# A change to a kernel

A Trainium2 kernel in Tile. Each change is traced through the code before it is run; then its result is given, and at the end why.

## The inputs

From the reference program:

~~~python
D_MODEL = 2048
BATCH = 1
SEQ = 256
DEPTH = 2
GRID_W = 64
CTX_LEN = 256
EXPAND = 2
D_INNER = EXPAND * D_MODEL
A_WIDTH = D_INNER // 2
H_A = 8
DV_A = A_WIDTH // H_A
DK_A = DV_A // 2
QK_WIDTH = H_A * DK_A
B_WIDTH = D_INNER - A_WIDTH
G_B = 8
GB_DIM = B_WIDTH // G_B
EVEN_IN = 2 * QK_WIDTH + 2 * A_WIDTH + 2 * B_WIDTH
C_WIDTH = D_INNER
ODD_IN = 4 * C_WIDTH
CONV_W = 3
CHUNK = 128
ROPE_BASE = 10000.0
EPS = 1e-6
N_EVEN = (DEPTH + 1) // 2
N_ODD = DEPTH // 2
kernel_name = "hybrid_retnet_fnet_shortconv_prefix_dit"
_drawn_inputs = setup_inputs
def setup_inputs(seed: int = 0) -> dict:
    key = jax.random.key(seed)
    ks = jax.random.split(key, 15)
    def nrm(k, shape, scale):
        return jax.random.normal(k, shape, jnp.float32) * scale
    base = jnp.asarray(np.log(-np.log1p(-2.0 ** (-5.0 - np.arange(H_A)))), jnp.float32)
    return {
        'x': nrm(ks[0], (BATCH, SEQ, D_MODEL), 1.0),
        'c': nrm(ks[1], (BATCH, D_MODEL), 1.0),
        'ctx': nrm(ks[2], (BATCH, CTX_LEN, D_MODEL), 1.0),
        'c_ctx': nrm(ks[3], (D_MODEL,), 1.0),
        'ada_w': nrm(ks[4], (DEPTH, D_MODEL, 3 * D_MODEL), 0.5 * D_MODEL ** -0.5),
        'ada_b': nrm(ks[5], (DEPTH, 3 * D_MODEL), 0.02),
        'norm_w': 1.0 + nrm(ks[6], (DEPTH, D_MODEL), 0.02),
        'ev_w_in': nrm(ks[7], (N_EVEN, D_MODEL, EVEN_IN), D_MODEL ** -0.5),
        'ret_decay_logit': base[None, None, :] + nrm(ks[8], (N_EVEN, 2, H_A), 0.1),
        'fno_w': nrm(ks[9], (N_EVEN, G_B, GB_DIM, GB_DIM), GB_DIM ** -0.5),
        'ev_w_out': nrm(ks[10], (N_EVEN, D_INNER, D_MODEL), D_INNER ** -0.5),
        'od_w_in': nrm(ks[11], (N_ODD, D_MODEL, ODD_IN), D_MODEL ** -0.5),
        'conv_w': nrm(ks[12], (N_ODD, CONV_W, C_WIDTH), CONV_W ** -0.5),
        'od_w_out': nrm(ks[13], (N_ODD, C_WIDTH, D_MODEL), C_WIDTH ** -0.5),
        'final_norm_w': 1.0 + nrm(ks[14], (D_MODEL,), 0.02),
    }
def setup_inputs(seed=0):
    import zlib
    import numpy as np
    out = dict(_drawn_inputs(seed))
    spreads = {}
    factors = {'norm_w': 4.967, 'final_norm_w': 2.785}
    for name, (base, spread) in spreads.items():
        noise = np.random.default_rng([zlib.crc32(name.encode()), seed]).standard_normal(out[name].shape)
        drawn = base * np.exp(spread * noise) if base else spread * noise
        out[name] = __import__('jax').numpy.asarray(drawn.astype(out[name].dtype))
    for name, factor in factors.items():
        out[name] = (out[name] * factor).astype(out[name].dtype)
    return out
~~~

## The kernel

This version passes the check below. Parts that the changes do not touch are left out, as marked.

~~~python
from contextlib import ExitStack
import numpy as np
import concourse.bass as bass
from concourse import mybir
F32 = mybir.dt.float32
F32R = mybir.dt.float32r
AF = mybir.ActivationFunctionType
ALU = mybir.AluOpType
AX = mybir.AxisListType
D = 2048
T = 256
H = 8
DK = 128
P = 128
EPS = 1e-6
C_C, C_CC, C_AB0, C_NW0, C_ABG, C_NW1, C_FNW, C_LOG, C_CV = 0, 16, 32, 64, 80, 144, 160, 176, 192
N_COLS = 288
K_D, K_CK, K_SK, K_CQ, K_SQ, K_SEL = 0, 512, 768, 1024, 1280, 1536
N_CST = 1538
def body(tc, a, out):
    nc = tc.nc
    es = ExitStack()
    with es:
# ... lines 24 to 32 stand in the diff
            nc.tensor.matmul(o, l, r, start=start, stop=stop, skip_group_check=True)
        def sub(o, x, hi):
            nc.vector.tensor_tensor(o, x, hi.bitcast(F32), op=ALU.subtract)
        def mul(o, x, y):
            nc.vector.tensor_tensor(o, x, y, op=ALU.mult)
# ... lines 38 to 44 stand in the diff
        nc.vector.memset(eps[:], EPS)
        gv = const.tile([P, 64], F32, name="gv")
        mods = const.tile([P, 64], F32, name="mods")
        lg = const.tile([P, 48], F32, name="lg")
        sc32 = const.tile([P, 16, 32], F32, name="sc32")
        def load_raw(src):
            raw = wp.tile([P, 2048], F32, tag="raw", name="raw")
            nc.sync.dma_start(raw[:], src)
            return raw
        def split_w(raw):
            parts = []
            for hf in range(2):
                sl = raw[:, hf * 1024:(hf + 1) * 1024]
                hi = wp.tile([P, 1024], F32R, tag="whi", name="whi")
                lo = wp.tile([P, 1024], F32R, tag="wlo", name="wlo")
                nc.scalar.copy(hi[:], sl)
# ... lines 61 to 70 stand in the diff
                raw = load_raw(wd[i0 + kt])
                bg()
                for hf, (hi, lo) in enumerate(split_w(raw)):
                    for k4 in range(4):
                        kc = kt * 8 + hf * 4 + k4
                        fst, lst = kc == 0, kc == nkt * 8 - 1
                        for t, st in zip(ps, streams):
                            x = st[kc // 2]
                            for m in range(2):
# ... lines 80 to 85 stand in the diff
            for kt in range(4):
                raw = load_raw(wd[i0 + kt])
                bg()
                for hf, (hi, lo) in enumerate(split_w(raw)):
                    for k2 in range(2):
                        kc = kt * 4 + hf * 2 + k2
                        fst, lst = kc == 0, kc == 15
                        wh, wl = hi[:, k2 * 512:k2 * 512 + 512], lo[:, k2 * 512:k2 * 512 + 512]
                        for t, st in zip(ps, streams):
                            x = st[kc // 2]
                            for m in range(2):
                                xh = x[:, kc % 2, m * 128:m * 128 + 128]
                                xl = x[:, kc % 2, 256 + m * 128:256 + m * 128 + 128]
# ... lines 99 to 104 stand in the diff
            nc.scalar.copy(r[:], t[:, :, 256:512])
            s = pool.tile([P, 2, 256], F32, tag=name, bufs=bufs, name=name)
            add(s[:], t[:, :, 0:256], r[:])
            return s
        def rstd_bc(pool, ps_sum, n):
            r = pool.tile([P, 256], F32, tag="rstd", bufs=2, name="rstd")
            nc.scalar.activation(r[:], ps_sum, AF.Sqrt, bias=eps[:], scale=1.0 / n)
            nc.vector.reciprocal(r[:], r[:])
            return r
        def modulate(pool, dst, x, col, shift, rs):
            t = pool.tile([P, 256], F32, tag="modt", bufs=3, name="modt")
            nc.vector.scalar_tensor_tensor(t[:], x, col, rs[:], op0=ALU.mult, op1=ALU.mult)
            nc.scalar.activation(dst[:, 0:256], t[:], AF.Identity, bias=shift)
            nc.vector.scalar_tensor_tensor(dst[:, 256:512], t[:], shift, dst[:, 0:256].bitcast(F32),
                                           op0=ALU.add, op1=ALU.subtract)
        def split_act(dst, y):
            nc.scalar.copy(dst[:, :, 0:256], y)
            sub(dst[:, :, 256:512], y, dst[:, :, 0:256])
        hx = [act_tile(f"hx{e}", f"hx{e}") for e in range(8)]
        hc = [act_tile(f"c{e}", f"hc{e}") for e in range(8)]
# ... lines 125 to 202 stand in the diff
                raw = load_raw(a["adaT"][j])
                nc.vector.tensor_tensor_reduce(out=raw[:], in0=raw[:], in1=scb[:], scale=1.0, scalar=0.0,
                                               op0=ALU.mult, op1=ALU.add, accum_out=gv[:, j:j + 1])
            return f
        tasks.extend(mk_task(j) for j in range(64))
        nc.scalar.activation(lg[:, 0:16], cols[:, C_LOG:C_LOG + 16], AF.Exp)
        nc.vector.tensor_scalar(lg[:, 16:32], lg[:, 0:16], 256.0 * -1.0, None, op0=ALU.mult)
        nc.vector.tensor_scalar(lg[:, 32:48], lg[:, 0:16], -1.0, None, op0=ALU.mult)
        tabD = cst[:, K_D:K_D + 512]
        def masks(h):
            m = rp.tile([P, 4, 256], F32, tag="m4", bufs=2, name="mask")
            t1 = rp.tile([P, 512], F32, tag="t2", bufs=5, name="mt")
            t2 = rp.tile([P, 512], F32, tag="t2", bufs=5, name="mt")
            mx = m[:, 0:2, :].rearrange("p a b -> p (a b)")
            mc = m[:, 2:4, :].rearrange("p a b -> p (a b)")
            nc.vector.tensor_scalar(t1[:], tabD, 0.0, lg[:, 32 + h:33 + h], op0=ALU.max, op1=ALU.mult)
            nc.vector.tensor_scalar(t2[:], tabD, 0.0, lg[:, 8 + h:9 + h], op0=ALU.min, op1=ALU.mult)
            add(t1[:], t1[:], t2[:])
            nc.scalar.activation(mx, t1[:], AF.Exp)
            nc.scalar.activation(t2[:], tabD, AF.Exp, scale=lg[:, 32 + h:33 + h], bias=lg[:, 16 + h:17 + h])
            nc.scalar.activation(mc, tabD, AF.Exp, scale=lg[:, 8 + h:9 + h], bias=lg[:, 24 + h:25 + h])
            add(mc, mc, t2[:])
            return m
        def rope(t, tag, cc, ss):
            sw = rp.tile([P, 2, 256], F32, tag="t2", bufs=5, name="sw")
            nc.scalar.copy(sw[0:64, :, :], t[64:128, :, :])
            nc.scalar.copy(sw[64:128, :, :], t[0:64, :, :])
            o = rp.tile([P, 2, 256], F32, tag=tag, bufs=1, name=tag)
            mul(o[:], t, cst[:, cc:cc + 256].unsqueeze(1).to_broadcast([P, 2, 256]))
# ... lines 232 to 264 stand in the diff
            nc.scalar.activation(g[:], s[:], AF.Silu)
            return g
        w0 = a["w0"]
# ... lines 268 to 296 stand in the diff
            for hh in range(2):
# ... lines 298 to 365 stand in the diff
                            c0 = cs * 256 + d * 128
                            zh_, zl_ = zh[:, c, c0:c0 + 128], zl[:, c, c0:c0 + 128]
                            ph_, pl_ = ph[:, c, cs * 256:cs * 256 + 256], pl[:, c, cs * 256:cs * 256 + 256]
                            mm(o, zh_, ph_, n == 0, False)
# ... lines 370 to 379 stand in the diff
        add(mods[:], gv[:], cols[:, C_ABG:C_ABG + 64])
        nc.vector.scalar_tensor_tensor(mods[:, 16:32], mods[:, 16:32], 1.0, cols[:, C_NW1:C_NW1 + 16],
                                       op0=ALU.add, op1=ALU.mult)
        l1 = es.enter_context(tc.tile_pool(name="l1", bufs=1))
        x1 = [l1.tile([P, 2, 256], F32, name=f"x1_{b}") for b in range(8)]
        def residual(t, b, gcol, xin, dst, acc):
            s = lr(l1, t)
            sq = l1.tile([P, 2, 256], F32, tag="t2", bufs=5, name="sq")
            for m in range(2):
                nc.vector.scalar_tensor_tensor(dst[:, m, :], s[:, m, :], mods[:, gcol + 2 * b + m:gcol + 2 * b + m + 1],
                                               xin[:, m, :], op0=ALU.mult, op1=ALU.add)
            if b == 0:
                nc.scalar.square(acc[:], dst[:])
            else:
                nc.scalar.square(sq[:], dst[:])
                add(acc[:], acc[:], sq[:])
        def total(acc):
            ps = psum("tot")
            mm(ps[:, 0, 0:256], ones[:], acc[:, 0, :], True, False)
# ... lines 399 to 410 stand in the diff
            modulate(l1, h1[kc // 2][:, kc % 2, :], x1[kc // 2][:, kc % 2, :], mods[:, 16 + kc:17 + kc],
                     mods[:, 32 + kc:33 + kc], rs1)
        w1 = a["w1"]
        y1 = []
        for b in range(16):
            tcg, = group_t(w1, b * 8, 2, [h1])
            scg = lr(l1, tcg, "scg", 2)
            txt, = group_t(w1, b * 8 + 2, 2, [h1])
            z = lr(l1, txt, "z", 2)
            mul(z[:], z[:], scg[:])
            cv = l1.tile([P, 2, 256], F32, tag="cv", bufs=2, name="cv")
            for m in range(2):
                w = [cols[:, C_CV + j * 32 + 2 * b + m:C_CV + j * 32 + 2 * b + m + 1] for j in range(3)]
                z4 = z[:, m, :].rearrange("p (r w) -> p r w", w=64)
                c4 = cv[:, m, :].rearrange("p (r w) -> p r w", w=64)
                nc.vector.tensor_scalar(cv[:, m, :], z[:, m, :], w[1], None, op0=ALU.mult)
                nc.vector.scalar_tensor_tensor(c4[:, :, 1:64], z4[:, :, 0:63], w[0], c4[:, :, 1:64],
                                               op0=ALU.mult, op1=ALU.add)
                nc.vector.scalar_tensor_tensor(c4[:, :, 0:63], z4[:, :, 1:64], w[2], c4[:, :, 0:63],
                                               op0=ALU.mult, op1=ALU.add)
            tbg, = group_t(w1, b * 8 + 4, 2, [h1])
            sbg = lr(l1, tbg)
            mul(cv[:], cv[:], sbg[:])
            tg, = group_t(w1, b * 8 + 6, 2, [h1])
            sg = silu_lr(l1, tg, "t2", 5)
            mul(cv[:], cv[:], sg[:])
            y1.append(act_tile(f"a{b}" if b < 8 else f"c{b - 8}", f"y1_{b}"))
            split_act(y1[b], cv[:])
        acc1 = l1.tile([P, 2, 256], F32, tag="acc", name="acc1")
        for b in range(8):
            t, = group_t(a["w1o"], 4 * b, 4, [y1])
            residual(t, b, 48, x1[b], x1[b], acc1)
        rs2 = total(acc1)
        for b in range(8):
            o = l1.tile([P, 2, 256], F32, tag="t2", bufs=5, name="fo")
            for m in range(2):
                nc.vector.scalar_tensor_tensor(o[:, m, :], x1[b][:, m, :], cols[:, C_FNW + 2 * b + m:C_FNW + 2 * b + m + 1],
                                               rs2[:], op0=ALU.mult, op1=ALU.mult)
            nc.sync.dma_start(out[:, 2 * b:2 * b + 2, :], o[:])
def _tile_t(w):
    k = w.shape[0] // 1024
    return w.reshape(k, 8, P, 256).transpose(0, 2, 1, 3).reshape(k, P, 2048)
def _tile_n(w):
    return w.reshape(4, 4, P, 512).transpose(0, 2, 1, 3).reshape(4, P, 2048)
def _col(v):
    return v.reshape(-1, P).T
def _layout(i):
    f = {n: np.asarray(v) for n, v in i.items()}
    ada, w0, w1 = f["ada_w"], f["ev_w_in"][0], f["od_w_in"][0]
    ab = f["ada_b"]
    a = {}
    a["xT"] = f["x"][0].T.reshape(16, P, T).transpose(1, 0, 2)
    a["ctxT"] = f["ctx"][0].T.reshape(16, P, T).transpose(1, 0, 2)
    conv = np.concatenate([_col(f["conv_w"][0, j]) for j in range(3)], axis=1)
    a["cols"] = np.concatenate([
        _col(f["c"][0]), _col(f["c_ctx"]), _col(ab[0, D:2 * D]), _col(ab[0, 0:D]), _col(f["norm_w"][0]),
        _col(ab[0, 2 * D:]), _col(ab[1, D:2 * D]), _col(ab[1, 0:D]), _col(ab[1, 2 * D:]),
        _col(f["norm_w"][1]), _col(f["final_norm_w"]),
        np.broadcast_to(f["ret_decay_logit"][0].reshape(1, 16), (P, 16)), conv], axis=1)
    a["cb"] = np.broadcast_to(f["c"][0][None, :], (P, D))
    s = np.stack([ada[0][:, D:2 * D], ada[0][:, 0:D]])
    s = s.reshape(2, 4, 4, P, 8, 256).transpose(4, 1, 3, 2, 0, 5)
    a["ada0"] = s.reshape(32, P, 2048)
    g = np.concatenate([ada[0][:, 2 * D:].T, ada[1][:, D:2 * D].T, ada[1][:, 0:D].T, ada[1][:, 2 * D:].T])
    a["adaT"] = g.reshape(64, P, D)
    qo, ko, vo, gao, uo, gbo = 0, 1024, 2048, 4096, 6144, 8192
    st = np.concatenate([w0[:, ko:ko + 256], w0[:, qo:qo + 256], w0[:, vo:vo + 512]], axis=1)
    a["w0s"] = st.reshape(8, 2, P, 1024).transpose(0, 2, 1, 3).reshape(8, P, 2048)
    ts = []
    for pr in range(4):
        if pr:
            ts.append(_tile_t(w0[:, ko + 256 * pr:ko + 256 * pr + 256]))
            ts.append(_tile_t(w0[:, qo + 256 * pr:qo + 256 * pr + 256]))
            ts.append(_tile_n(w0[:, vo + 512 * pr:vo + 512 * pr + 512]))
        for hh in range(2):
            o = gao + 512 * pr + 256 * hh
            ts.append(_tile_t(w0[:, o:o + 256]))
    for gp in range(4):
        ts.append(_tile_n(w0[:, uo + 512 * gp:uo + 512 * gp + 512]))
        for gg in range(2):
            o = gbo + 512 * gp + 256 * gg
            ts.append(_tile_t(w0[:, o:o + 256]))
    a["w0"] = np.concatenate(ts)
    a["w0o"] = np.concatenate([_tile_t(f["ev_w_out"][0][:, 256 * b:256 * b + 256]) for b in range(8)])
    ts = []
    for b in range(16):
        for part in (1, 2, 0, 3):
            ts.append(_tile_t(w1[:, part * 4096 + 256 * b:part * 4096 + 256 * b + 256]))
    a["w1"] = np.concatenate(ts)
    a["w1o"] = np.concatenate([_tile_t(f["od_w_out"][0][:, 256 * b:256 * b + 256]) for b in range(8)])
    a["fno"] = f["fno_w"][0].reshape(8, 2, P, 256).transpose(0, 2, 1, 3)
# ... lines 502 to 507 left out
    cs, sn = np.cos(ang).T.astype(np.float32), np.sin(ang).T.astype(np.float32)
    ck = np.concatenate([cs, cs])
# ... lines 510 to 514 left out
    a["cst"] = np.concatenate([dd.transpose(1, 0, 2).reshape(P, 512), ck, sk, ck * ks, sk * ks, sel], axis=1)
    l = np.arange(256)
    th = 2 * np.pi * ((l[:, None] * l[None, :]) % 256) / 256
    dft = np.concatenate([np.cos(th) / 16, np.sin(th) / 16], axis=1).astype(np.float32)
    a["dft"] = dft.reshape(2, P, 512).transpose(1, 0, 2)
    return {n: np.ascontiguousarray(v, dtype=np.float32) for n, v in a.items()}
def kernel(**inputs):
# ... lines 522 to 532 left out
    return np.ascontiguousarray(o.transpose(1, 0, 2).reshape(D, T).T)[None]
~~~

## The check

Each version is built for the chip and then run in the instruction-level simulator with its race detector on. The run must end, and the outputs must be finite and agree with the reference within bounds. A version can fail by a data race, a semaphore race, a deadlock, NaN or inf, wrong values, a read of memory that it has not written, or a refusal by the build. The simulator fills memory that was never written with NaN and refuses most reads of bytes that still belong to an earlier tile. Tile gives a tile its slot at its first write; tiles of one tag take their slots in the order in which the code first writes them, while other ready work may be reordered; a deadlock over slots is found when the kernel is built.

## Change 1, to the kernel above

~~~diff
--- before.py
+++ after.py
@@ -24,9 +24,12 @@
         const = es.enter_context(tc.tile_pool(name="const", bufs=1))
         acts = es.enter_context(tc.tile_pool(name="acts", bufs=1))
         wp = es.enter_context(tc.tile_pool(name="wp", bufs=3))
-        pp = es.enter_context(tc.tile_pool(name="pp", bufs=4, space=bass.MemoryType.PSUM))
+        pp = es.enter_context(tc.tile_pool(name="pp", bufs=3, space=bass.MemoryType.PSUM))
+        ap = es.enter_context(tc.tile_pool(name="ap", bufs=2, space=bass.MemoryType.PSUM))
         def psum(name):
             return pp.tile([P, 2, 512], F32, tag="ps", name=name)
+        def bank(name):
+            return ap.tile([P, 512], F32, tag="bk", name=name)
         def act_tile(tag, name):
             return acts.tile([P, 2, 512], F32R, tag=tag, name=name)
         def mm(o, l, r, start, stop):
@@ -38,7 +41,7 @@
         def add(o, x, y):
             nc.vector.tensor_tensor(o, x, y, op=ALU.add)
         cols = const.tile([P, N_COLS], F32, name="cols")
-        nc.scalar.dma_start(cols[:], a["cols"])
+        nc.sync.dma_start(cols[:], a["cols"])
         ones = const.tile([P, P], F32, name="ones")
         nc.vector.memset(ones[:], 1.0)
         eps = const.tile([P, 1], F32, name="eps")
@@ -61,10 +64,15 @@
                 sub(lo[:], sl, hi[:])
                 parts.append((hi, lo))
             return parts
-        tasks = []
+        tasks, stages = [], []
         def bg():
             if tasks:
                 tasks.pop(0)()
+        def hook():
+            if stages:
+                f = stages.pop(0)
+                if f is not None:
+                    f()
         def group_t(wd, i0, nkt, streams):
             ps = [psum("gT") for _ in streams]
             for kt in range(nkt):
@@ -80,6 +88,7 @@
                                 c0 = k4 * 256 + m * 128
                                 mm(t[:, m, :], hi[:, c0:c0 + 128], x[:, kc % 2, :], fst, False)
                                 mm(t[:, m, 0:256], lo[:, c0:c0 + 128], x[:, kc % 2, 0:256], False, lst)
+                    hook()
             return ps
         def group_n(wd, i0, streams):
             ps = [psum("gN") for _ in streams]
@@ -99,6 +108,7 @@
                                 mm(t[:, m, :], xh, wh, fst, False)
                                 mm(t[:, m, :], xl, wh, False, False)
                                 mm(t[:, m, :], xh, wl, False, lst)
+                    hook()
             return ps
         def lr(pool, t, name="t2", bufs=5):
             r = pool.tile([P, 2, 256], F32, tag="t2", bufs=5, name="lr_r")
@@ -125,78 +135,113 @@
         r_es = ExitStack()
         rp = r_es.enter_context(tc.tile_pool(name="ret", bufs=1))
         cst = rp.tile([P, N_CST], F32, name="cst")
+        nc.sync.dma_start(cst[:], a["cst"])
         xT = [acts.tile([P, 4, 256], F32, tag=f"a{q}", name=f"xT{q}") for q in range(4)]
         cT = [acts.tile([P, 4, 256], F32, tag=f"a{4 + q}", name=f"cT{q}") for q in range(4)]
-        for q in range(4):
-            nc.scalar.dma_start(xT[q][:], a["xT"][:, q * 4:q * 4 + 4, :])
-        for q in range(4):
-            nc.scalar.dma_start(cT[q][:], a["ctxT"][:, q * 4:q * 4 + 4, :])
-        nc.scalar.dma_start(cst[:], a["cst"])
+        def load_x(tiles, src):
+            for q in range(4):
+                nc.sync.dma_start(tiles[q][:], src[:, q * 4:q * 4 + 4, :])
+        def load_ada(e):
+            return [load_raw(a["ada0"][e * 4 + kq]) for kq in range(4)]
+        def norm_sums(tiles, rs, ps):
+            for q in range(4):
+                sq = rp.tile([P, 4, 256], F32, tag="m4", bufs=2, name="sq4")
+                nc.scalar.square(sq[:], tiles[q][:])
+                for k in range(4):
+                    mm(ps[:, 0:256], ones[:], sq[:, k, :], q == 0 and k == 0, q == 3 and k == 3)
+            nc.scalar.activation(rs[:], ps[:, 0:256], AF.Sqrt, bias=eps[:], scale=1.0 / D)
+            nc.vector.reciprocal(rs[:], rs[:])
         scol = const.tile([P, 32], F32, name="scol")
         nc.scalar.activation(scol[:], cols[:, C_C:C_C + 32], AF.Silu)
         nc.vector.tensor_copy(sc32[:, :, 0:16], scol[:, 0:16].unsqueeze(2).to_broadcast([P, 16, 16]))
         nc.vector.tensor_copy(sc32[:, :, 16:32], scol[:, 16:32].unsqueeze(2).to_broadcast([P, 16, 16]))
         nc.vector.tensor_scalar(cols[:, C_AB0:C_AB0 + 16], cols[:, C_AB0:C_AB0 + 16], 1.0, None, op0=ALU.add)
-        stat = psum("stat")
         rs_x = rp.tile([P, 256], F32, tag="rstd", bufs=2, name="rs_x")
         rs_c = rp.tile([P, 256], F32, tag="rstd", bufs=2, name="rs_c")
-        for s, (src, rs) in enumerate(((xT, rs_x), (cT, rs_c))):
-            for q in range(4):
-                sq = rp.tile([P, 4, 256], F32, tag="m4", bufs=2, name="sq4")
-                nc.scalar.square(sq[:], src[q][:])
-                for k in range(4):
-                    mm(stat[:, s, 0:256], ones[:], sq[:, k, :], q == 0 and k == 0, q == 3 and k == 3)
-            nc.scalar.activation(rs[:], stat[:, s, 0:256], AF.Sqrt, bias=eps[:], scale=1.0 / D)
-            nc.vector.reciprocal(rs[:], rs[:])
-        pk = psum("pk")
-        pq = psum("pq")
-        pvx = psum("pvx")
-        pvc = None
-        for e in range(8):
-            for kq in range(4):
-                raw = load_raw(a["ada0"][e * 4 + kq])
-                for t in range(4):
-                    mm(pq[32 * t:32 * t + 32, 1, :], sc32[:, kq * 4 + t, :], raw[:, t * 512:t * 512 + 512],
-                       kq == 0, kq == 3)
+        load_x(xT, a["xT"])
+        pk, pvx, pvc = psum("pk"), psum("pvx"), psum("pvc")
+        norm_sums(xT, rs_x, pvx[:, 0, :])
+        gp, pq = bank("gemv"), bank("pq")
+        def gemv(raw, kq):
+            for t in range(4):
+                mm(gp[32 * t:32 * t + 32, :], sc32[:, kq * 4 + t, :], raw[:, t * 512:t * 512 + 512], kq == 0, kq == 3)
+        def gather():
             gs = rp.tile([P, 512], F32, tag="t2", bufs=5, name="gs")
-            nc.vector.tensor_copy(gs[:], pq[:, 1, :])
+            nc.vector.tensor_copy(gs[:], gp[:])
+            return gs
+        def modulation(e, gs):
             for n in range(4):
-                mm(pq[:, 1, 2 * n:2 * n + 2], gs[:, n * 128:n * 128 + 128], cst[:, K_SEL:K_SEL + 2], True, True)
+                mm(gp[:, 2 * n:2 * n + 2], gs[:, n * 128:n * 128 + 128], cst[:, K_SEL:K_SEL + 2], True, True)
             md = rp.tile([P, 4, 2], F32, tag="md", bufs=2, name="md")
-            add(md[:, 0:2, :], pq[:, 1, 0:4].rearrange("p (n s) -> p n s", s=2),
+            add(md[:, 0:2, :], gp[:, 0:4].rearrange("p (n s) -> p n s", s=2),
                 cols[:, C_AB0 + 2 * e:C_AB0 + 2 * e + 2].unsqueeze(2).to_broadcast([P, 2, 2]))
-            add(md[:, 2:4, :], pq[:, 1, 4:8].rearrange("p (n s) -> p n s", s=2),
+            add(md[:, 2:4, :], gp[:, 4:8].rearrange("p (n s) -> p n s", s=2),
                 cols[:, C_AB0 + 16 + 2 * e:C_AB0 + 18 + 2 * e].unsqueeze(2).to_broadcast([P, 2, 2]))
             mul(md[:, 0:2, :], md[:, 0:2, :],
                 cols[:, C_NW0 + 2 * e:C_NW0 + 2 * e + 2].unsqueeze(2).to_broadcast([P, 2, 2]))
-            raw = load_raw(a["w0s"][e])
-            if pvc is None:
-                pvc = psum("pvc")
-            for k2, (hi, lo) in enumerate(split_w(raw)):
+            return md
+        def mod_stream(e, md, s):
+            dst, src, rs = ((hx, xT, rs_x), (hc, cT, rs_c))[s]
+            for k2 in range(2):
                 kc = 2 * e + k2
-                fst, lst = kc == 0, kc == 15
-                for s, (dst, src, rs) in enumerate(((hx, xT, rs_x), (hc, cT, rs_c))):
-                    modulate(rp, dst[e][:, k2, :], src[kc // 4][:, kc % 4, :], md[:, k2, s:s + 1],
-                             md[:, 2 + k2, s:s + 1], rs)
-                for s, st in enumerate((hx, hc)):
-                    xh, xl = st[e][:, k2, 0:256], st[e][:, k2, 256:512]
-                    blocks = [(0, pk, s, 0), (128, pk, s, 1)]
-                    if s == 0:
-                        blocks += [(256, pq, 0, 0), (384, pq, 0, 1)]
-                    for c0, t, b, m in blocks:
-                        o = t[:, b, m * 256:m * 256 + 256]
-                        mm(o, hi[:, c0:c0 + 128], xh, fst and m == 0, False)
-                        mm(o, hi[:, c0:c0 + 128], xl, False, False)
-                        mm(o, lo[:, c0:c0 + 128], xh, False, lst)
-                    t = (pvx, pvc)[s]
-                    for m in range(2):
-                        xh = st[e][:, k2, m * 128:m * 128 + 128]
-                        xl = st[e][:, k2, 256 + m * 128:256 + m * 128 + 128]
-                        mm(t[:, m, :], xh, hi[:, 512:1024], fst, False)
-                        mm(t[:, m, :], xl, hi[:, 512:1024], False, False)
-                        mm(t[:, m, :], xh, lo[:, 512:1024], False, lst)
+                modulate(rp, dst[e][:, k2, :], src[kc // 4][:, kc % 4, :], md[:, k2, s:s + 1],
+                         md[:, 2 + k2, s:s + 1], rs)
+        def main_k(e, w, s, blocks):
+            for k2, (hi, lo) in enumerate(w):
+                kc = 2 * e + k2
+                x = (hx, hc)[s][e]
+                xh, xl = x[:, k2, 0:256], x[:, k2, 256:512]
+                for c0, t, m in blocks:
+                    o = t[:, m * 256:m * 256 + 256]
+                    mm(o, hi[:, c0:c0 + 128], xh, kc == 0 and m == 0, False)
+                    mm(o, hi[:, c0:c0 + 128], xl, False, False)
+                    mm(o, lo[:, c0:c0 + 128], xh, False, kc == 15)
+        def main_v(e, w, s):
+            t = (pvx, pvc)[s]
+            for k2, (hi, lo) in enumerate(w):
+                kc = 2 * e + k2
+                x = (hx, hc)[s][e]
+                for m in range(2):
+                    xh, xl = x[:, k2, m * 128:m * 128 + 128], x[:, k2, 256 + m * 128:256 + m * 128 + 128]
+                    mm(t[:, m, :], xh, hi[:, 512:1024], kc == 0, False)
+                    mm(t[:, m, :], xl, hi[:, 512:1024], False, False)
+                    mm(t[:, m, :], xh, lo[:, 512:1024], False, kc == 15)
+        kq_x = [(0, pk[:, 0, :], 0), (128, pk[:, 0, :], 1), (256, pq, 0), (384, pq, 1)]
+        k_c = [(0, pk[:, 1, :], 0), (128, pk[:, 1, :], 1)]
+        raws = load_ada(0)
+        for kq in range(4):
+            gemv(raws[kq], kq)
+        gs = gather()
+        md = modulation(0, gs)
+        mod_stream(0, md, 0)
+        w = split_w(load_raw(a["w0s"][0]))
+        load_x(cT, a["ctxT"])
+        for e in range(8):
+            more = e < 7
+            if e:
+                mod_stream(e, md, 1)
+            raws = load_ada(e + 1) if more else None
+            main_k(e, w, 0, kq_x)
+            if more:
+                gemv(raws[0], 0)
+            main_v(e, w, 0)
+            if e == 0:
+                norm_sums(cT, rs_c, pvc[:, 0, :])
+                mod_stream(0, md, 1)
+            if more:
+                for kq in range(1, 4):
+                    gemv(raws[kq], kq)
+                gs = gather()
+                wn = split_w(load_raw(a["w0s"][e + 1]))
+            main_k(e, w, 1, k_c)
+            if more:
+                md = modulation(e + 1, gs)
+                mod_stream(e + 1, md, 0)
+            main_v(e, w, 1)
+            if more:
+                w = wn
         scb = const.tile([P, 2048], F32, name="scb")
-        nc.scalar.dma_start(scb[:], a["cb"])
+        nc.sync.dma_start(scb[:], a["cb"])
         nc.scalar.activation(scb[:], scb[:], AF.Silu)
         def mk_task(j):
             def f():
@@ -232,33 +277,32 @@
             mul(sw[:], sw[:], cst[:, ss:ss + 256].unsqueeze(1).to_broadcast([P, 2, 256]))
             add(o[:], o[:], sw[:])
             return o
-        def retention(pr, q, k, kc, v, sga, yA):
-            for hh in range(2):
-                h = 2 * pr + hh
-                m = masks(h)
-                S = psum("S")
-                for jc in range(4):
-                    src = k if jc < 2 else kc
-                    mm(S[:, jc // 2, (jc % 2) * 256:(jc % 2) * 256 + 256],
-                       src[:, hh, (jc % 2) * 128:(jc % 2) * 128 + 128], q[:, hh, :], True, True)
-                sm = rp.tile([P, 4, 256], F32, tag="m4", bufs=2, name="sm")
-                mul(sm[:].rearrange("p a b -> p (a b)"), S[:].rearrange("p a b -> p (a b)"),
-                    m[:].rearrange("p a b -> p (a b)"))
-                o = psum("o")
+        def retention(hh, m, q, k, kc, v):
+            got = {}
+            def scores():
+                for j2, src in enumerate((k, kc)):
+                    S = bank("S")
+                    for jc in range(2):
+                        mm(S[:, jc * 256:jc * 256 + 256], src[:, hh, jc * 128:jc * 128 + 128], q[:, hh, :], True, True)
+                    mx = m[:, 2 * j2:2 * j2 + 2, :].rearrange("p a b -> p (a b)")
+                    mul(mx, S[:], mx)
+            def values():
+                o = got["o"] = bank("o")
+                vv = v()
                 for e in range(2):
                     for jc in range(4):
-                        mm(o[:, 0, e * 256:e * 256 + 256], v[:, jc, hh * 256 + e * 128:hh * 256 + e * 128 + 128],
-                           sm[:, jc, :], jc == 0, jc == 3)
-                o2 = o[:, 0, :].rearrange("p (e t) -> p e t", e=2)
-                sq = rp.tile([P, 2, 256], F32, tag="t2", bufs=5, name="sq")
-                nc.scalar.square(sq[:], o2)
+                        mm(o[:, e * 256:e * 256 + 256], vv[:, jc, hh * 256 + e * 128:hh * 256 + e * 128 + 128],
+                           m[:, jc, :], jc == 0, jc == 3)
+                sq = got["sq"] = rp.tile([P, 2, 256], F32, tag="t2", bufs=5, name="sq")
+                nc.scalar.square(sq[:], o[:].rearrange("p (e t) -> p e t", e=2))
                 add(sq[:, 0, :], sq[:, 0, :], sq[:, 1, :])
-                mm(o[:, 1, 0:256], ones[:], sq[:, 0, :], True, True)
-                rs = rstd_bc(rp, o[:, 1, 0:256], 256)
-                t = rp.tile([P, 2, 256], F32, tag="t2", bufs=5, name="ot")
-                mul(t[:], o2, rs[:].unsqueeze(1).to_broadcast([P, 2, 256]))
-                mul(t[:], t[:], sga[hh][:])
-                split_act(yA[h], t[:])
+            def norm():
+                ps = bank("ss")
+                mm(ps[:, 0:256], ones[:], got["sq"][:, 0, :], True, True)
+                rs = rstd_bc(rp, ps[:, 0:256], 256)
+                t = got["t"] = rp.tile([P, 2, 256], F32, tag="ot", bufs=2, name="ot")
+                mul(t[:], got["o"][:].rearrange("p (e t) -> p e t", e=2), rs[:].unsqueeze(1).to_broadcast([P, 2, 256]))
+            return scores, values, norm, got
         def silu_lr(pool, t, tag, nb=2):
             s = lr(pool, t)
             g = pool.tile([P, 2, 256], F32, tag=tag, bufs=nb, name=tag)
@@ -268,29 +312,32 @@
         iw = 0
         yA = [None] * 8
         for pr in range(4):
+            mk = [masks(2 * pr), masks(2 * pr + 1)]
+            vbox = []
             if pr == 0:
-                pk_x = pk[:, 0, :].rearrange("p (m t) -> p m t", m=2)
-                pk_c = pk[:, 1, :].rearrange("p (m t) -> p m t", m=2)
-                pq_x = pq[:, 0, :].rearrange("p (m t) -> p m t", m=2)
                 kc = rp.tile([P, 2, 256], F32, tag="kc", bufs=1, name="kc")
-                nc.scalar.copy(kc[:], pk_c)
-                k = rope(pk_x, "k", K_CK, K_SK)
-                q = rope(pq_x, "q", K_CQ, K_SQ)
-                pv = [pvx, pvc]
+                nc.scalar.copy(kc[:], pk[:, 1, :].rearrange("p (m t) -> p m t", m=2))
+                k = rope(pk[:, 0, :].rearrange("p (m t) -> p m t", m=2), "k", K_CK, K_SK)
+                q = rope(pq[:].rearrange("p (m t) -> p m t", m=2), "q", K_CQ, K_SQ)
             else:
                 tk, tkc = group_t(w0, iw, 2, [hx, hc])
                 iw += 2
                 k = rope(lr(rp, tk)[:], "k", K_CK, K_SK)
-                r = rp.tile([P, 2, 256], F32, tag="t2", bufs=5, name="lr_r")
-                nc.scalar.copy(r[:], tkc[:, :, 256:512])
-                kc = rp.tile([P, 2, 256], F32, tag="kc", bufs=1, name="kc")
-                add(kc[:], tkc[:, :, 0:256], r[:])
+                kc = lr(rp, tkc, "kc", 1)
                 tq, = group_t(w0, iw, 2, [hx])
                 iw += 2
                 q = rope(lr(rp, tq)[:], "q", K_CQ, K_SQ)
+            h0, h1 = [retention(hh, mk[hh], q, k, kc, lambda: vbox[0]) for hh in range(2)]
+            if pr == 0:
+                pv = [pvx, pvc]
+                stages += [None, h0[0], h1[0], h0[1], h0[2], h1[1], None, h1[2]]
+            else:
+                stages += [None, h0[0], None, h1[0], None, None, None, None]
+                stages += [None, h0[1], None, h0[2], None, h1[1], None, h1[2]]
                 pv = group_n(w0, iw, [hx, hc])
                 iw += 4
             v = rp.tile([P, 4, 512], F32, tag="v", bufs=1, name="v")
+            vbox.append(v)
             nc.scalar.copy(v[:, 0:2, :], pv[0][:])
             nc.scalar.copy(v[:, 2:4, :], pv[1][:])
             sga = []
@@ -298,68 +345,65 @@
                 tg, = group_t(w0, iw, 2, [hx])
                 iw += 2
                 sga.append(silu_lr(rp, tg, "sga"))
-            for hh in range(2):
-                yA[2 * pr + hh] = act_tile(f"a{2 * pr + hh}", f"yA{2 * pr + hh}")
-            retention(pr, q, k, kc, v, sga, yA)
+            for hh, hd in enumerate((h0, h1)):
+                y = yA[2 * pr + hh] = act_tile(f"a{2 * pr + hh}", f"yA{2 * pr + hh}")
+                t = hd[3]["t"]
+                mul(t[:], t[:], sga[hh][:])
+                split_act(y, t[:])
         r_es.close()
         f_es = ExitStack()
         fp = f_es.enter_context(tc.tile_pool(name="fou", bufs=1))
         tr = fp.tile([P, 2, 512], F32, tag="ul", name="tr")
-        nc.scalar.dma_start(tr[:], a["dft"])
+        nc.sync.dma_start(tr[:], a["dft"])
         th = fp.tile([P, 2, 512], F32R, name="th")
         tl = fp.tile([P, 2, 512], F32R, name="tl")
         nc.scalar.copy(th[:], tr[:])
         sub(tl[:], tr[:], th[:])
-        yB = [None] * 8
-        for gp in range(4):
-            pu, = group_n(w0, iw, [hx])
-            iw += 4
-            uh = fp.tile([P, 2, 512], F32R, tag="uh", name="uh")
-            ul = fp.tile([P, 2, 512], F32R, tag="ul", name="ul")
-            nc.scalar.copy(uh[:], pu[:])
-            sub(ul[:], pu[:], uh[:])
-            for gg in range(2):
-                g = 2 * gp + gg
-                tg, = group_t(w0, iw, 2, [hx])
-                iw += 2
-                sgb = silu_lr(fp, tg, "sgb", 1)
-                wr = fp.tile([P, 2, 256], F32, tag="t2", bufs=5, name="wr")
-                nc.scalar.dma_start(wr[:], a["fno"][g])
+        ys = yA + [None] * 8
+        def fourier(g):
+            got = {}
+            def tables():
                 wgh = fp.tile([P, 2, 256], F32R, tag="wgh", name="wgh")
                 wgl = fp.tile([P, 2, 256], F32R, tag="wgl", name="wgl")
+                wr = got["wr"]
                 nc.scalar.copy(wgh[:], wr[:])
                 sub(wgl[:], wr[:], wgh[:])
-                pz = psum("pz")
+                zh = fp.tile([P, 2, 512], F32R, tag="zh", name="zh")
+                zl = fp.tile([P, 2, 512], F32R, tag="zl", name="zl")
                 for c in range(2):
+                    pz = bank("pz")
                     for cs in range(2):
-                        o = pz[:, c, cs * 256:cs * 256 + 256]
+                        o = pz[:, cs * 256:cs * 256 + 256]
                         for c2 in range(2):
                             c0 = cs * 256 + c * 128
                             mm(o, th[:, c2, c0:c0 + 128], wgh[:, c2, :], c2 == 0, False)
                             mm(o, tl[:, c2, c0:c0 + 128], wgh[:, c2, :], False, False)
                             mm(o, th[:, c2, c0:c0 + 128], wgl[:, c2, :], False, c2 == 1)
-                zh = fp.tile([P, 2, 512], F32R, tag="zh", name="zh")
-                zl = fp.tile([P, 2, 512], F32R, tag="zl", name="zl")
-                nc.scalar.copy(zh[:, :, 0:256], pz[:, :, 0:256])
-                sub(zl[:, :, 0:256], pz[:, :, 0:256], zh[:, :, 0:256])
-                nc.scalar.activation(zh[:, :, 256:512], pz[:, :, 256:512], AF.Copy, scale=-1.0)
-                nc.vector.scalar_tensor_tensor(zl[:, :, 256:512], pz[:, :, 256:512], -1.0,
-                                               zh[:, :, 256:512].bitcast(F32), op0=ALU.mult, op1=ALU.subtract)
-                pP = psum("pP")
-                for ch in range(2):
-                    c0 = gg * 256 + ch * 128
-                    for lc in range(2):
-                        o = pP[:, ch, :]
-                        mm(o, uh[:, lc, c0:c0 + 128], th[:, lc, :], lc == 0, False)
-                        mm(o, ul[:, lc, c0:c0 + 128], th[:, lc, :], False, False)
-                        mm(o, uh[:, lc, c0:c0 + 128], tl[:, lc, :], False, lc == 1)
+                    nc.scalar.copy(zh[:, c, 0:256], pz[:, 0:256])
+                    sub(zl[:, c, 0:256], pz[:, 0:256], zh[:, c, 0:256])
+                    nc.scalar.activation(zh[:, c, 256:512], pz[:, 256:512], AF.Copy, scale=-1.0)
+                    nc.vector.scalar_tensor_tensor(zl[:, c, 256:512], pz[:, 256:512], -1.0,
+                                                   zh[:, c, 256:512].bitcast(F32), op0=ALU.mult, op1=ALU.subtract)
+                got["z"] = zh, zl
+            def tokens():
+                uh, ul = ubox[-1]
                 ph = fp.tile([P, 2, 512], F32R, tag="ph", name="ph")
                 pl = fp.tile([P, 2, 512], F32R, tag="pl", name="pl")
-                nc.scalar.copy(ph[:], pP[:])
-                sub(pl[:], pP[:], ph[:])
-                py = psum("py")
+                for ch in range(2):
+                    pP = bank("pP")
+                    c0 = (g % 2) * 256 + ch * 128
+                    for lc in range(2):
+                        mm(pP[:], uh[:, lc, c0:c0 + 128], th[:, lc, :], lc == 0, False)
+                        mm(pP[:], ul[:, lc, c0:c0 + 128], th[:, lc, :], False, False)
+                        mm(pP[:], uh[:, lc, c0:c0 + 128], tl[:, lc, :], False, lc == 1)
+                    nc.scalar.copy(ph[:, ch, :], pP[:])
+                    sub(pl[:, ch, :], pP[:], ph[:, ch, :])
+                got["p"] = ph, pl
+            def product():
+                (zh, zl), (ph, pl) = got["z"], got["p"]
+                py = got["y"] = bank("py")
                 for d in range(2):
-                    o = py[:, 0, d * 256:d * 256 + 256]
+                    o = py[:, d * 256:d * 256 + 256]
                     n = 0
                     for c in range(2):
                         for cs in range(2):
@@ -370,10 +414,41 @@
                             mm(o, zh_, pl_, False, False)
                             mm(o, zl_, ph_, False, n == 3)
                             n += 1
+            def gate(sgb):
                 y = fp.tile([P, 2, 256], F32, tag="t2", bufs=5, name="yf")
-                mul(y[:], py[:, 0, :].rearrange("p (d t) -> p d t", d=2), sgb[:])
-                yB[g] = act_tile(f"c{g}", f"yB{g}")
-                split_act(yB[g], y[:])
+                mul(y[:], got["y"][:].rearrange("p (d t) -> p d t", d=2), sgb[:])
+                ys[8 + g] = act_tile(f"c{g}", f"yB{g}")
+                split_act(ys[8 + g], y[:])
+            def load():
+                wr = got["wr"] = fp.tile([P, 2, 256], F32, tag="wr", bufs=1, name="wr")
+                nc.sync.dma_start(wr[:], a["fno"][g])
+            return load, tables, tokens, product, gate
+        ubox = []
+        last = None
+        for gp in range(4):
+            g0, g1 = fourier(2 * gp), fourier(2 * gp + 1)
+            g0[0]()
+            stages += [None, last, None, None, g0[1], None, None, None]
+            stages += [None, g0[2], None, g0[3], None, g1[1], g1[2], None]
+            pu, = group_n(w0, iw, [hx])
+            iw += 4
+            uh = fp.tile([P, 2, 512], F32R, tag="uh", name="uh")
+            ul = fp.tile([P, 2, 512], F32R, tag="ul", name="ul")
+            nc.scalar.copy(uh[:], pu[:])
+            sub(ul[:], pu[:], uh[:])
+            ubox.append((uh, ul))
+            g1[0]()
+            tg, = group_t(w0, iw, 2, [hx])
+            iw += 2
+            g0[4](silu_lr(fp, tg, "sgb", 1))
+            tg, = group_t(w0, iw, 2, [hx])
+            iw += 2
+            sgb = silu_lr(fp, tg, "sgb", 1)
+            def last(g1=g1, sgb=sgb):
+                g1[3]()
+                g1[4](sgb)
+        stages += [None, last]
+        t_out, = group_t(a["w0o"], 0, 4, [ys])
         while tasks:
             bg()
         f_es.close()
@@ -399,12 +474,12 @@
             mm(ps[:, 0, 0:256], ones[:], acc[:, 1, :], False, True)
             return rstd_bc(l1, ps[:, 0, 0:256], D)
         acc0 = l1.tile([P, 2, 256], F32, tag="acc", name="acc0")
-        ys = yA + yB
         for b in range(8):
             xr = l1.tile([P, 2, 256], F32, tag="t2", bufs=5, name="xr")
-            nc.scalar.dma_start(xr[:], a["xT"][:, 2 * b:2 * b + 2, :])
-            t, = group_t(a["w0o"], 4 * b, 4, [ys])
-            residual(t, b, 0, xr, x1[b], acc0)
+            nc.sync.dma_start(xr[:], a["xT"][:, 2 * b:2 * b + 2, :])
+            if b:
+                t_out, = group_t(a["w0o"], 4 * b, 4, [ys])
+            residual(t_out, b, 0, xr, x1[b], acc0)
         rs1 = total(acc0)
         h1 = [act_tile(f"hx{e}", f"h1_{e}") for e in range(8)]
         for kc in range(16):
~~~

### Trace

1. Hunks in order.
   - Pools: `pp` goes from 4 to 3 buffers of two PSUM banks; new `ap` has 2 buffers of one bank (tag `bk`).
   - `cols`, `cst`, `xT`, `cT`, `cb`, `dft`, `xr` loads move to `nc.sync`.
   - `stages` and `hook()` run closures after each half of a weight tile in `group_t` and `group_n`.
   - The first phase is rebuilt: four `ada0` tiles loaded ahead, GEMV in bank `gp`, q in bank `pq`, `pvx`/`pvc` also used for the norm sums, next weights split early into `wn`.
   - `retention` becomes closures; the mask tile receives the scores in place; new tag `ot`, 2 buffers.
   - The Fourier part becomes closures; new tag `wr`, 1 buffer; `ys` is a list filled as it goes.
   - The first `w0o` group moves before `f_es.close()`.

2. PSUM. `pp` takes 3×2 = 6 banks and `ap` 2, total 8 of 8. Each `bk` tile is 512 fp32 = 2 KiB. It fits exactly.

3. SBUF bytes per partition.
   - `const`: 1152+512+32+256+256+192+2048+128+8192 = 12768.
   - `acts`: 24 tags × 4096 = 98304.
   - `wp`: 3×8192 + 6×4096 = 49152.
   - `ret`: cst 6152 padded to 6176, m4 8192, t2 10240, rstd 2048, md 64, modt 3072, k/q/kc 6144, v 8192, sga 4096, ot 4096 = 52320.
   - Sum 212544. The Trainium skill's SBUF page gives 224 KiB less a 16 KiB carveout, about 208 KiB. It fits with about 300 bytes spare.
   - `fou`: th+tl 8192, uh+ul 8192, wgh+wgl 4096, zh+zl 8192, ph+pl 8192, t2 10240, sgb 2048, wr 2048 = 51200, below `ret`. `l1` is about 46 KB.

4. Four raws over three slots: does `load_ada` lock up? The fourth raw's DMA waits for the release of raw 0, whose only readers are `gemv(raws[0], 0)`. That needs `sc32` (from `cols`, earlier on sync) and, on PE, the preceding `norm_sums(xT)`, whose `xT` loads precede the raws. Nothing it needs stands behind the blocked DMA. In trip e=0, `load_ada(1)` comes after `w0s[0]` and `cT` on sync, and `main_k(0, w, 0, ...)` needs only those and `hx[0]`. In e=6 the same holds with `w` already split. The wait ends.

5. Four `whi` over three slots: `w` holds two when `wn` asks for two more. `wn[0]` takes the third; the copy into `wn[1]` waits for `w[0]`, last read at k2=0 of `main_v(e, w, 1)`, traced later. Does that matmul need something behind the blocked copy on ScalarE or VectorE? It reads `hc[e]`, written by `mod_stream(e, md, 1)` before the split. The PE work before it is `main_k(e, w, 1, k_c)` and the `modulation` matmuls, which need `gs`; `gather()` stands before the split on VectorE. The `md` adds and `mod_stream(e+1, md, 0)` sit behind the blocked copy, but `main_v(e, w, 1)` reads neither. No cycle; `wlo` goes the same way.

6. Accumulation bits. `pk[:, 0, :]`, `pq` and `pk[:, 1, :]` each begin with `kc == 0 and m == 0`, which clears the bank; the m=1 columns then find clear bits and overwrite, as the PSUM page of the Trainium skill states. `gemv` starts each 32-partition quadrant at kq=0 and its group stays open across other matmuls, but those go to other banks. `norm_sums` uses `pvx[:, 0, :]` and `pvc[:, 0, :]` before their kc=0 matmuls; those start afresh after the Sqrt has read the sum. `modulation` overwrites columns 0 to 7 of `gp` after `gather` has copied it, and the next GEMV follows the `md` adds.

7. First-phase data. `hx[0]` is written by `mod_stream(0, md, 0)` before the loop; `hc[0]` after `rs_c` at e=0; for e≥1 `hx[e]` at the tail of trip e−1 and `hc[e]` at the head of trip e. `md` has two buffers and both streams read the right one. After e=7 no raws or `wn` are made.

8. Retention hooks. A two-tile `group_t` fires 4 hooks, `group_n` 8. For pr=0, 8 stages meet 8 hooks in the two `sga` groups. For pr=1..3, 16 stages meet 8+8, and the list is empty when `tk` and `tq` run. `values` calls `v()`, that is `vbox[0]`, always after `vbox.append(v)` and the trace of both copies. The lambda sees the current `vbox` because its stages finish within the same trip.

9. Retention values. `mul(mx, S[:], mx)` takes one PSUM input and writes SBUF; j2=0 covers jc 0,1 from `k`, j2=1 covers jc 2,3 from `kc`, and `values` reads `m[:, jc, :]` against `v[:, jc]`: same pairing as before. Banks: two `S` per head, then `o` plus `ss`, released by the `ot` multiply before the other head's `o`. m4 holds two masks, next written after both heads' `values`; `sq` takes one of five t2 slots.

10. Fourier hooks, 16 per trip. `g0` tables at hook 5 of `group_n`, its tokens and product at hooks 2 and 4 of the first `group_t`, then the gate; `g1` tables and tokens at hooks 2 and 3 of the second; `last` at hook 2 of the next `group_n`. `ubox[-1]` is set before any tokens. `wr`: `g1[0]()` follows `g0`'s tables, and the next `g0[0]()` follows `g1`'s. `zh`, `ph` and `sgb` with one buffer are each consumed before the next first write. `py` of `g1` is read by its gate at once, so at most two banks are live.

11. Does `t_out` read an unset `ys[15]`? The list is passed by reference; kc=0..7 reads `ys[0..3]`, `last` fires at the second hook, and `ys[15]` is first indexed at kc=30. It is set by then. `t_out` keeps one of three slots across `f_es.close()` until `residual`; two remain, and no group with two streams runs there. Tasks are drained before `mods`.

12. Sync queue. `wr`, `tr` and `xr` loads may wait for slots, but the releasing instructions come earlier in the code and need no later DMA. Names: `gp` and `h1` are rebound only after the closures using the old values have run.

13. Weighing: no fault was met. The riskiest new access is the early split into `wn` with four tiles over three slots; it is closed by `main_v(e, w, 1)` reading only `hc[e]` and the old `w`. The remaining doubt is the SBUF margin of about 300 bytes and how the builder takes the waits in steps 4 and 5. A pass is forecast.

Verdict before the run: it passes the check (chance of passing: 82 in 100).

### Result

The version passed the check.

## Why change 1 passed

A near version deadlocked:

~~~text
DeadlockException: Deadlock detected!
Tile sq4_269 (needed by I-270, InstActivation from kernel.py::150) is waiting for a slot of tag 'm4' of pool 'ret' (bufs=2); all of that tag's slots are held by sq4_257, sq4_263.
Tile stat_256 (needed by I-259, InstMatmult from kernel.py::36) is waiting for a slot of tag 'bk' of pool 'ap' (bufs=2); all of that tag's slots are held by gemv_150, pq_151.
Tile whi_311 (needed by I-313, InstTensorCopy from kernel.py::63) is waiting for a slot of tag 'whi' (without tag= or offset=, a tile's tag is its name) of pool 'wp' (bufs=3); all of that tag's slots are held by whi_196, whi_200, whi_307.
[cut]
~~~

From that version to this one:

~~~diff
--- before.py
+++ after.py
@@ -144,6 +144,5 @@
         def load_ada(e):
             return [load_raw(a["ada0"][e * 4 + kq]) for kq in range(4)]
-        def norm_sums(tiles, rs):
-            ps = bank("stat")
+        def norm_sums(tiles, rs, ps):
             for q in range(4):
                 sq = rp.tile([P, 4, 256], F32, tag="m4", bufs=2, name="sq4")
@@ -161,6 +160,6 @@
         rs_c = rp.tile([P, 256], F32, tag="rstd", bufs=2, name="rs_c")
         load_x(xT, a["xT"])
-        norm_sums(xT, rs_x)
         pk, pvx, pvc = psum("pk"), psum("pvx"), psum("pvc")
+        norm_sums(xT, rs_x, pvx[:, 0, :])
         gp, pq = bank("gemv"), bank("pq")
         def gemv(raw, kq):
@@ -228,5 +227,5 @@
             main_v(e, w, 0)
             if e == 0:
-                norm_sums(cT, rs_c)
+                norm_sums(cT, rs_c, pvc[:, 0, :])
                 mod_stream(0, md, 1)
             if more:
~~~

The risk is a third tile of tag `bk` while `gp` and `pq` hold both slots of `ap` (`bufs=2`). `gp` is first written by `gemv` before the loop, and `pq` by `main_k(e, w, 0, kq_x)` at e == 0, ahead of `norm_sums` for `cT`. `gp` is reused by every `gemv` and `modulation` up to `e + 1` = 7, and `pq` collects q until the `rope` after the loop, so neither slot frees at e == 0: the last access to `gp` is `modulation(7, gs)` in trip e == 6, and that of `pq` comes after the loop.

At e == 0 the near version called `norm_sums(cT, rs_c)`, whose `ps = bank("stat")` needed a third slot. The message says so: `stat_256` waits for tag `bk`, held by `gemv_150` and `pq_151`. The rest follows likely: the sum matmuls cannot run, so `sq4_257` and `sq4_263` keep both `m4` slots and `sq4_269` waits. Without `rs_c` there is no `hc[0]`, `main_v(e, w, 1)` cannot release `w`, and `whi_311` waits.

This version passes `pvc[:, 0, :]`, part of a `pp` tile that must live anyway, so no slot of tag `bk` is requested. The borrowing is sound because the Sqrt reads the sum before `main_v(0, w, 1)`, whose first matmul there has `kc == 0` as start and clears the bank's bits, as the PSUM page of the Trainium skill states. The rule that a tile waits until a slot of its tag is released is shown by the message.

On a chip. No chip run of this version is shown, and a pass in the simulator leaves that open.

The trace in hindsight. The forecast rested mainly on steps 4 and 5, the `raw` and `whi` waits, and those close. The decisive point was only brushed: step 6 notes that `norm_sums` uses `pvx[:, 0, :]` and `pvc[:, 0, :]`, but for accumulation bits, and step 2 counts banks (6 + 2 = 8) without asking who holds the two `bk` slots through the loop. The pass settles the SBUF margin of about 300 bytes and the builder's handling of the waits in steps 4 and 5. Step 12's claim on the sync queue was asserted without a count.

To carry over. When a change moves long-lived accumulators into a small PSUM pool, list for each tag which tiles stay live across the loop, and check that every other request for that tag inside the loop still finds a slot.
